# A change to a kernel

A Trainium2 kernel in raw Bass. Each change is traced through the code before it is run; then its result is given, and at the end why.

## The inputs

From the reference program:

~~~python
D_MODEL = 1024
BATCH = 1
SEQ = 512
DEPTH = 1
GRID_W = 64
CTX_LEN = 256
D_MIX = D_MODEL
RET_DIM = 64
RET_WIDTH = D_MIX // 2
RET_HEADS = RET_WIDTH // RET_DIM
RWKV_DIM = 64
RWKV_WIDTH = D_MIX - RET_WIDTH
RWKV_HEADS = RWKV_WIDTH // RWKV_DIM
DECAY_LORA = 64
ICLR_LORA = 64
GATE_LORA = 128
CHUNK = 128
CONV_W = 3
N_EXPERTS = 16
EC_CAPACITY = 2
D_EXPERT = D_MODEL
ROPE_BASE = 10000.0
NORM_EPS = 1e-6
RWKV_GN_EPS = 64e-5
RET_COLS = 5 * RET_WIDTH
RWKV_SPLITS = (RWKV_WIDTH, RWKV_WIDTH, RWKV_WIDTH, DECAY_LORA, DECAY_LORA, ICLR_LORA, GATE_LORA, GATE_LORA)
RWKV_COLS = sum(RWKV_SPLITS)
D_IN = RET_COLS + RWKV_COLS
DEPTH_2 = 2
N_MIXERS = 3
HEAD_DIM = 64
EPS = 1e-6
NEG_INF = -1e30
A_HEADS = D_MODEL // HEAD_DIM
A_WINDOWS = (128, 512, 2048)
A_DILATIONS = (1, 4, 16)
A_GROUPS = len(A_WINDOWS)
ROPE_THETA = 500000.0
ROPE_DIMS = HEAD_DIM // 4
B_CONV_WIDTH = 3
C_Q_HEADS = D_MODEL // HEAD_DIM
C_KV_HEADS = 4
C_THETA = 10000.0
Q_BLOCK = 128
D_FF = 4 * D_MODEL
def setup_inputs(seed=0):
    out = dict(first_inputs(seed))
    for name, value in second_inputs(seed + 1).items():
        if name != "x":
            out[name + "_2"] = value
    return out
def setup_inputs(seed=0):
    import zlib
    import numpy as np
    out = dict(_drawn_inputs(seed))
    spreads = {}
    factors = {'rwkv_lnx_b': 8.0,
     'norm1_2': 2.787,
     'a_q_gain_2': 8.0,
     'a_k_gain_2': 8.0,
     'norm2_2': 3.792}
    for name, (base, spread) in spreads.items():
        noise = np.random.default_rng([zlib.crc32(name.encode()), seed]).standard_normal(out[name].shape)
        drawn = base * np.exp(spread * noise) if base else spread * noise
        out[name] = __import__('jax').numpy.asarray(drawn.astype(out[name].dtype))
    for name, factor in factors.items():
        out[name] = (out[name] * factor).astype(out[name].dtype)
    return out
~~~

## The kernel

This version passes the check below. Parts that the changes do not touch are left out, as marked.

~~~python
from contextlib import ExitStack
import numpy as np
import concourse.bass as bass
from concourse import mybir
F32 = mybir.dt.float32
F32R = mybir.dt.float32r
U32 = mybir.dt.uint32
ALU = mybir.AluOpType
ACT = mybir.ActivationFunctionType
AX = mybir.AxisListType.X
P = 128
D = 1024
KD = D // P
T = 512
TC = 256
TA = T + TC
NT = T // P
NTC = TC // P
HD = 64
CH = 64
# ... lines 21 to 24 left out
RET_H = RET_W // HD
# ... lines 26 to 53 left out
class Stream:
# ... lines 55 to 58 left out
        self.slot, self.before = [], []
# ... lines 60 to 70 left out
    def place(self, pieces, shape, split, n_slot):
        p = len(self.panels)
        s = min(range(n_slot), key=lambda i: self.holder[i])
        self.slot.append(s)
        self.before.append(self.holder[s] if self.counts[s] else -1)
        self.holder[s] = p
        self.counts[s] += 16 * len(pieces)
        self.panels.append(pieces)
        self.landed.append(self.counts[s])
        self.shape.append(shape)
        self.order.append(len(self.split))
        if split:
            self.split.append(p)
# ... lines 84 to 153 left out
def consts():
# ... lines 155 to 157 left out
    out["ident"] = np.eye(P, dtype=f)
# ... lines 159 to 175 left out
    out["rope"] = np.stack([np.cos(ang), np.sin(ang)], 1).astype(f)
# ... lines 177 to 184 left out
    near = np.zeros((P, RET_H, 2, P))
    for d, gap in enumerate((ahead, -ahead)):
        near[:, :, d] = np.where(gap[:, None] >= 0, gamma[None, :, None] ** np.maximum(gap, 0)[:, None], 0)
    out["ret_near"] = near.astype(f)
# ... lines 189 to 201 left out
    out["near"] = np.where(outside, f(-1e30), f(0)).astype(f)
    m1 = np.abs(i[:, None] - i[None]) > 64
    m2 = (i[:, None] % 4) != (i[None] % 4)
    out["stride"] = np.stack([np.where(m1, f(-1e30), f(0)), np.where(m2, f(-1e30), f(0))], 1).astype(f)
# ... lines 206 to 235 left out
def front(nc, g, a, h_all, h_hi, h_lo):
# ... lines 237 to 246 left out
    kept = sem("mod_rows_kept")
# ... lines 248 to 252 left out
    turned = sem("pre_mix_turned")
# ... lines 254 to 267 left out
    with ExitStack() as tmp, nc.Block() as block:
# ... lines 269 to 300 left out
        def _(act):
            act.dma_start(g.ident[:], a["c_ident"]).then_inc(loaded[0], 16)
# ... lines 303 to 328 left out
            for k in range(KD + 1):
                if k < KD:
                    act.wait_ge(turned, KD + k + 1)
# ... lines 332 to 337 left out
        def _(pe):
            def turn(i):
# ... lines 340 to 346 left out
                for j in range(nt):
                    last = nc.tensor.transpose(by_tile(i, nt)[:, j], xn[:, b + j, k * P:(k + 1) * P], g.ident[:])
                last.then_inc(turned, 1)
            pe.wait_ge(loaded[0], 16 * (1 + len(rows[0])))
            nc.tensor.transpose(params[:, 0, :], raw[:, 0, :], g.ident[:]).then_inc(params_turned, 1)
            pe.wait_ge(silu_ready, 1)
            for n in range(n_panel):
                w = st.take(pe)
                if n >= 2:
                    pe.wait_ge(kept, n - 1)
                mod_panel(nc, g, part[n % 2], w, halves).then_inc(st.used, 1)
            pe.wait_ge(loaded[1], 16 * (1 + len(rows[1]) + len(rows[2])))
            for n in (1, 2):
                last = nc.tensor.transpose(params[:, n, :], raw[:, n, :], g.ident[:])
# ... lines 361 to 363 left out
            pe.wait_ge(kept, n_panel)
            for i in range(2 * n_panel):
                h = halves[i % 2]
                last = nc.tensor.transpose(mod_acc[i % 2][:, i // 2, :], mod_rows[h, i // 2, :], g.ident[h, h])
# ... lines 368 to 371 left out
        def _(dve):
            V = nc.vector
            def keep(n):
# ... lines 375 to 377 left out
                last.then_inc(kept, 1)
# ... lines 379 to 405 left out
            for k in range(KD):
                dve.wait_ge(turned, k + 1)
# ... lines 408 to 411 left out
class TokenNorm:
    def __init__(self, nc, g, tmp, name, x, banks, gain, permuted, out=None, shift=None, hi=None, lo=None, xn=None, junk=None):
# ... lines 414 to 422 left out
        self.turned = g.sem(name + "_turned")
# ... lines 424 to 446 left out
    def turn(self, pe):
        flip = lambda k, j: self.nc.tensor.transpose(self.banks[k % 4].rearrange(self.order, j=NT)[:, j], self.xn[:, j, k * P:(k + 1) * P],
                                                     self.g.ident[:])
        for j in range(NT):
            pe.wait_ge(self.scaled, j + 1)
            for k in range(4):
                last = flip(k, j)
                if j == NT - 1:
                    last.then_inc(self.turned, 1)
        for k in range(4, KD):
# ... lines 457 to 459 left out
            last.then_inc(self.turned, 1)
    def round(self, act, k):
        act.wait_ge(self.turned, k + 1)
        self.nc.scalar.activation(self.hi[:, k], self.banks[k % 4], ACT.Copy, scale=self.gain(k)).then_inc(self.rounded, 1)
    def lower(self, dve, k):
        src = self.banks[k % 4]
        if self.hi is None:
            dve.wait_ge(self.turned, k + 1)
# ... lines 468 to 472 left out
class PostNorm:
# ... lines 474 to 488 left out
    def spread_out(self, dve):
        self.nc.vector.tensor_tensor(self.diag[:], self.g.ident[:].unsqueeze(1).to_broadcast([P, KD, P]),
# ... lines 491 to 529 left out
def retention_inputs(nc, g, hT, q_tok, k_tok, v_tok, gates, rope, loads):
# ... lines 531 to 538 left out
    with ExitStack() as tmp, nc.Block() as block:
# ... lines 540 to 571 left out
        def rotate(dve, x):
            v = x[:, :, :].rearrange("p t (h d) -> p t h d", d=HD)
            x1, x2 = v[:, :, :, 0:32], v[:, :, :, 32:64]
            cos, sin = (rope[:, i].unsqueeze(2).to_broadcast([P, NT, RET_H, 32]) for i in range(2))
# ... lines 576 to 610 left out
def retention_states(nc, g, q_tok, k_tok, v_tok, qT, kT, S, fade, hop):
    sem = g.sem
    turned = sem("ret_turned")
# ... lines 614 to 619 left out
    with ExitStack() as tmp, nc.Block() as block:
# ... lines 621 to 624 left out
        def _(pe):
            def turn(n):
# ... lines 627 to 629 left out
                for t in range(NT):
                    src = q_tok[:, t] if x == "q" else k_tok[:, NTC + t]
                    last = nc.tensor.transpose(acc[n % 2][:, t, :], src[:, hp * P:(hp + 1) * P], g.ident[:])
                last.then_inc(turned, 1)
# ... lines 634 to 645 left out
        def _(act):
            for n, (x, hp) in enumerate(jobs):
                act.wait_ge(turned, n + 1)
# ... lines 649 to 683 left out
def retention(nc, g, qT, kT, v_tok, gates, S, near, reach, latT):
# ... lines 685 to 688 left out
    applied = sem("ret_applied")
# ... lines 690 to 698 left out
    with ExitStack() as tmp, nc.Block() as block:
# ... lines 700 to 711 left out
        def _(act):
            g.stream.round_until(act, g.stream.taken + 2)
            for hp in range(4):
                act.wait_ge(applied, hp + 1)
# ... lines 716 to 725 left out
        def _(pe):
# ... lines 727 to 733 left out
            def apply(hp):
# ... lines 735 to 751 left out
                last.then_inc(applied, 1)
# ... lines 753 to 768 left out
        def _(dve):
            V = nc.vector
            def decay(hp):
                dve.wait_ge(scored, hp + 1)
                if hp:
                    dve.wait_ge(applied, hp)
                for e in range(2):
                    for d in range(2):
                        last = V.tensor_tensor(dec[e][:, :, d], sc[e][:], near[:, 2 * hp + e, d].unsqueeze(1).to_broadcast([P, NT, P]), ALU.mult)
# ... lines 778 to 826 left out
def rwkv_project(nc, g, hT, low, rkv, loads):
# ... lines 828 to 834 left out
    with ExitStack() as tmp, nc.Block() as block:
# ... lines 836 to 843 left out
        def _(pe):
# ... lines 845 to 854 left out
            for hp in range(4):
# ... lines 856 to 859 left out
                elif hp == 1:
# ... lines 861 to 1014 left out
def rwkv_scan(nc, g, hp, f, tri):
# ... lines 1016 to 1032 left out
    with ExitStack() as tmp, nc.Block() as block:
# ... lines 1034 to 1060 left out
        eye = lambda h: g.ident[head(h), head(h)]
# ... lines 1062 to 1071 left out
        def _(pe):
            mm = nc.tensor.matmul
            dve = lambda d, job: pe.wait_ge(dve_done[d], dve_jobs.index(job) + 1)
            act = lambda d, job: pe.wait_ge(act_done[d], act_jobs.index(job) + 1)
# ... lines 1076 to 1083 left out
            def run(name, d):
# ... lines 1085 to 1087 left out
                elif name == "SK":
                    for h, s in both_heads(NB // 2):
                        last = mm(cell(d, name, h, s, NB // 2), f.Kh[head(h), d, chunk(s)], f.A[head(h), d, chunk(s)], start=True, stop=True)
                elif name == "SR":
# ... lines 1092 to 1096 left out
                elif name == "KT":
                    dve(d, "SK")
                    last = turn(name, d, f.Kh[:, d])
                elif name == "BT":
                    act(d, "KT")
                    last = turn(name, d, f.Bh[:, d])
                elif name == "AT":
                    dve(d, "N3")
                    last = turn(name, d, f.A[:, d])
                elif name == "M0":
# ... lines 1107 to 1111 left out
                elif name == "AKV":
# ... lines 1113 to 1116 left out
                elif name[0] == "T":
# ... lines 1118 to 1124 left out
                elif name[0] == "M":
# ... lines 1126 to 1132 left out
                elif name[0] == "N":
# ... lines 1134 to 1138 left out
                elif name == "XA":
# ... lines 1140 to 1142 left out
                elif name == "XV":
                    dve(d, "N4")
                    last = product(name, d, MT, WV)
                elif name == "ZA":
# ... lines 1147 to 1149 left out
                elif name == "ZV":
                    act(d, "XV")
                    last = product(name, d, E[LV % 2], XV)
                elif name == "YA":
                    act(d, "ZA")
                    last = product(name, d, MT, T1)
                elif name == "YV":
                    act(d, "ZV")
                    last = product(name, d, MT, ZV)
                elif name == "G":
                    dve(d, "YA")
                    last = product(name, d, XA, Bt)
                elif name == "H":
# ... lines 1163 to 1167 left out
                elif name == "RP":
# ... lines 1169 to 1171 left out
                elif name[0] == "S":
# ... lines 1173 to 1178 left out
                elif name == "Y":
# ... lines 1180 to 1201 left out
        def _(dve):
            V = nc.vector
            mask = lambda i, d, n: tri[:, i, d].unsqueeze(1).to_broadcast([P, n, CH])
            def run(name, d):
                own = lambda job: dve.wait_ge(dve_done[d], dve_jobs.index(job) + 1)
                if name == "MT":
                    own("SB")
                    step.link(dve, V.tensor_tensor(MT[d], AT[d][:], mask(2, d, NB), ALU.mult))
# ... lines 1210 to 1217 left out
                dve.wait_ge(pe_done[d], pe_jobs.index(name) + 1)
                if name in ("SB", "SK"):
                    for b, c in enumerate(halves):
                        last = V.tensor_tensor((AT if name == "SB" else AK)[d][:, c], part(d, name, b), mask(0, d, NB // 2), ALU.mult)
                elif name == "SR":
                    for b, dst in enumerate((RB, RK)):
                        last = V.tensor_tensor(dst[d][:], part(d, name, b, NL), mask(1, d, NL), ALU.mult)
                elif name[0] in "MN":
# ... lines 1226 to 1230 left out
                elif name in ("YA", "YV"):
# ... lines 1232 to 1234 left out
                elif name == "G":
# ... lines 1236 to 1238 left out
                elif name == "H":
# ... lines 1240 to 1242 left out
                elif name == "RP":
# ... lines 1244 to 1246 left out
                elif name[0] == "S":
# ... lines 1248 to 1257 left out
        def _(act):
            def run(name, d):
                act.wait_ge(pe_done[d], pe_jobs.index(name) + 1)
# ... lines 1261 to 1280 left out
        def _(pool):
            for lv in range(1, LV + 1):
                for d in range(2):
                    if lv == 1:
                        pool.wait_ge(dve_done[d], dve_jobs.index("SB") + 1)
                    if lv >= 3:
                        pool.wait_ge(pe_done[d], pe_jobs.index(f"T{lv - 2}") + 1)
                    nc.gpsimd.tensor_tensor(E[lv % 2][d][:], AT[d][:], tri[:, 2 + lv, d].unsqueeze(1).to_broadcast([P, NB, CH]),
                                            ALU.mult).then_inc(pool_done[d], 1)
def rwkv_out(nc, g, hp, f, low, par, latT):
# ... lines 1291 to 1305 left out
    with ExitStack() as tmp, nc.Block() as block:
# ... lines 1307 to 1323 left out
        def _(pe):
# ... lines 1325 to 1338 left out
            for i in range(2 * n_panel):
                h = halves[i % 2]
                last = nc.tensor.transpose(turn[i % 2][:, i // 2], mod_rows[h, i // 2, :], g.ident[h, h])
# ... lines 1342 to 1359 left out
        def _(dve):
# ... lines 1361 to 1384 left out
            elif hp in (0, 3):
# ... lines 1386 to 1449 left out
def project_mixed(nc, g, name, xT, hi, lo, x, x_loads, loads, post_of, norm_of):
# ... lines 1451 to 1459 left out
    with ExitStack() as tmp, nc.Block() as block:
# ... lines 1461 to 1473 left out
        def _(pe):
            for n in range(n_panel):
# ... lines 1476 to 1478 left out
                elif n == 2:
# ... lines 1480 to 1536 left out
def router(nc, g, h2T, w_r, pick, tokrow, tokcol, xsT, selT, spare):
# ... lines 1538 to 1556 left out
    with ExitStack() as tmp, nc.Block() as block:
# ... lines 1558 to 1578 left out
        def _(pe):
            def turn_tokens(i):
# ... lines 1581 to 1583 left out
                for k in range(4):
                    src = h2T[:, 4 * c + k, :].rearrange("c (p j) -> c j p", j=NT)[:, j]
                    last = nc.tensor.transpose(bank[4 + i % 4][:, k * P:(k + 1) * P], src, g.ident[:])
# ... lines 1587 to 1593 left out
            for j in range(NT):
                last = nc.tensor.transpose(half(logit)[:, j], rows[:, j * P:(j + 1) * P], g.ident[0:E_N, 0:E_N])
# ... lines 1596 to 1599 left out
            for j in range(NT):
                last = nc.tensor.transpose(turn[0:E_N, j * P:(j + 1) * P], aff[:, j, :], g.ident[:])
# ... lines 1602 to 1608 left out
            nc.tensor.transpose(logit[:, 0:E_N], idxf[:].rearrange("e a c -> e (a c)"), g.ident[0:E_N, 0:E_N])
            nc.tensor.transpose(logit[:, E_N:2 * E_N], val[:].rearrange("e a c -> e (a c)"), g.ident[0:E_N, 0:E_N]).then_inc(cols_turned, 1)
# ... lines 1611 to 1684 left out
def expert_order():
    order = [("gate_up", e) for e in range(3)]
    for q in range(E_N // 2):
        order += [("gate_up", e) for e in (2 * q + 3, 2 * q + 4) if e < E_N][:1]
        order.append(("down", q))
        order += [("gate_up", 2 * q + 4)] * (2 * q + 4 < E_N)
    return order
def experts(nc, g, xsT, ye):
# ... lines 1693 to 1698 left out
    turned = sem("moe_gate_up_turned")
# ... lines 1700 to 1702 left out
    with ExitStack() as tmp, nc.Block() as block:
# ... lines 1704 to 1709 left out
        gate_up_done = lambda e: p0 + int(ends[order.index(("gate_up", e))])
        down_done = lambda q: p0 + int(ends[order.index(("down", q))])
# ... lines 1712 to 1717 left out
        def _(pe):
# ... lines 1719 to 1732 left out
            def turn_over(e):
                pe.wait_ge(copied, 2 * e + 2)
                for i in range(2):
                    if e:
                        pe.wait_ge(hidden, 2 * (e - 1) + i + 1)
                    for k in range(4):
                        last = nc.tensor.transpose(turn[i][:, k], gu[:, e % 2, 4 * i + k, :], g.ident[:])
                    last.then_inc(turned, 1)
# ... lines 1741 to 1763 left out
        def _(act):
            for e in range(E_N):
                act.wait_ge(st.used, gate_up_done(e))
                if e >= 2:
                    act.wait_ge(turned, 2 * (e - 1))
# ... lines 1769 to 1771 left out
                for i in range(2):
                    act.wait_ge(turned, 2 * e + i + 1)
# ... lines 1774 to 1831 left out
            post.spread_out(dve)
            post.copy_rows(dve)
            for j in range(NT):
                post.take(dve, j, 0, acc[2 * j % 4][:])
                post.mean(dve, j)
                post.take(dve, j, 1, acc[(2 * j + 1) % 4][:])
                if j:
                    norm.mean(dve, j - 1)
                post.add(dve, j, x, norm.x_ready)
                if j:
                    norm.scale(dve, j - 1)
            norm.mean(dve, NT - 1)
            norm.scale(dve, NT - 1)
            for k in range(KD):
                norm.lower(dve, k)
GH = 8
HALF = GH * HD
N_GROUP = 6
# ... lines 1850 to 1856 stand in the diff
    for n in range(N_GROUP):
        per = 2 if n % 3 == 0 else 1
        for u in range(4 * per):
            s = PER_GROUP * (n + 1) + 2 + 2 * u if n + 1 < N_GROUP else LAST_STARTS[u]
            units.append((n, u // per, u % per, s))
    return units
def dilated(nc, g, f, groups, acc, spill, tables, restore, moves, num, md, o_tok, o_hi, o_lo):
    sem, st = g.sem, g.stream
    p0 = st.taken
    filled = sem("a_filled")
    emptied = sem("a_emptied")
    meaned = sem("a_mean_ready")
    rooted = sem("a_root_ready")
    normed = sem("a_normed")
    tables_loaded = sem("a_tables_loaded")
    q_turned, k_turned = sem("a_q_turned"), sem("a_k_turned")
    q_written, k_written = sem("a_q_written"), sem("a_k_written")
    scored = sem("a_scored")
# ... lines 1875 to 1877 left out
    turned = sem("a_turned")
    copied = sem("a_turned_copied")
    applied = sem("a_applied")
    kept = sem("a_kept")
    shifted, weighed = sem("a_shifted"), sem("a_weights_ready")
    out_ready = sem("a_out_ready")
    o_turned = sem("a_o_turned")
    o_rounded = sem("a_o_rounded")
    o_lowered = sem("a_o_lowered")
    step = Tally(sem("a_steps"))
    spilled, restored, num_moved, md_moved = spill[1], restore[2], moves[0][2], moves[1][2]
    moved = 8 * len(moves)
    units = dilated_units()
    group_units = [[u for u, unit in enumerate(units) if unit[0] == n] for n in range(N_GROUP)]
    is_near = lambda n: n % 3 == 0
    flat = lambda x: x.rearrange("p j t -> p (j t)")
    near_queries = lambda x: x.rearrange("p (i c) t -> p i (c t)", i=2)
    by_query = lambda n, x: near_queries(x) if is_near(n) else x
# ... lines 1896 to 1901 stand in the diff
        pv = tmp.enter_context(nc.psum_tensor("a_pv", [P, 2, NT, HD], F32))
        k_bank = pv[:].rearrange("p e j d -> p (e j d)")
        top = tmp.enter_context(nc.sbuf_tensor("a_top", [P, NT, GH], F32))
        wt = tmp.enter_context(nc.sbuf_tensor("a_wt", [P, 3, NT, GH], F32))
        wd = tmp.enter_context(nc.sbuf_tensor("a_wd", [P, 3, NT, GH], F32))
        every = lambda x, n: x.unsqueeze(1).to_broadcast([P, n, NT, x.shape[2]])
        low, den = md[:, :, :, 0], md[:, :, :, 1]
        wide = lambda x: x.unsqueeze(3).to_broadcast([P, NT, x.shape[2], HD])
        @block.sync
        def _(sp):
            sp.dma_start(spill[0], f.x).then_inc(spilled, 16)
            for dst, src in tables:
                sp.dma_start(dst, src).then_inc(tables_loaded, 16)
            st.load_until(sp, p0 + 11)
            sp.wait_ge(kept, 4)
            for dst, src, landed in moves:
                sp.dma_start(dst, src).then_inc(landed, 16)
            st.load_until(sp, p0 + 29)
            sp.wait_ge(kept, 16)
# ... lines 1921 to 1929 left out
        def _(pe):
            w = None
            tp_free, pv_free = None, None
            def project(m):
                nonlocal w
                part, r, j = m // NT // 2, m // NT % 2, m % NT
                n = m // PER_GROUP
# ... lines 1937 to 1940 left out
                if m >= N_SLOT:
                    if j == 0:
                        pe.wait_ge(o_lowered, 4)
                    left = lambda a, i: (o_hi, o_lo)[a][0][:, i, j * P:(j + 1) * P]
# ... lines 1945 to 1950 left out
                elif r:
                    last.then_inc(filled, 1)
            def turn_in(n, hp):
# ... lines 1954 to 1959 left out
                for j in range(NT):
                    last = nc.tensor.transpose(tp[:, j], f.q[:, j, c], g.ident[:])
# ... lines 1962 to 1965 left out
                for j in range(NT):
                    last = nc.tensor.transpose(k_bank[:, j * P:(j + 1) * P], f.k[:, j, c], g.ident[:])
                last.then_inc(k_turned, 1)
                pv_free = (k_written, 4 * n + hp + 1)
            def score(u):
                n, hp, i, s = units[u]
                near = is_near(n)
# ... lines 1973 to 1976 left out
                for i, j in enumerate(tiles(u)):
                    first = j * P if near else HALO + j * P
                    if not near:
                        pieces = [(j, j + 1)]
                    else:
                        pieces = [(j - 1, j + 1)] if j else [(NT - 1, NT), (0, 1)]
                    c = 0
                    for lo, hi in pieces:
                        for e in range(2):
                            d = slice(HD * e, HD * (e + 1))
                            last = nc.tensor.matmul(by_query(n, sc[e][:])[:, i, c:c + (hi - lo) * P], f.qT[d, hp, first:first + P],
                                                    f.kT[d, hp, lo * P:hi * P], start=True, stop=True)
                        c += (hi - lo) * P
                last.then_inc(scored, 1)
            def turn(u, e):
                nonlocal tp_free
                n = 2 * u + e
# ... lines 1994 to 2000 stand in the diff
                nonlocal pv_free
                n, hp, i, s = units[u]
                near = is_near(n)
                pe.wait_ge(copied, 2 * u + e + 1)
                if i == 0:
                    pe.wait_ge(*pv_free)
                h = slice((2 * hp + e) * HD, (2 * hp + e + 1) * HD)
                n_key = 2 if near else 1
                for i, j in enumerate(tiles(u)):
                    for c in range(n_key):
                        last = nc.tensor.matmul(pv[:, e, j], f.pT[e][:, n_key * i + c], groups[n].v[:, (j + c - 1) % NT if near else j, h],
                                                start=(c == 0), stop=(c == n_key - 1))
                last.then_inc(applied, 1)
                if e and u + 1 == len(units) or e and units[u + 1][0:2] != (n, hp):
                    pv_free = (kept, 4 * n + hp + 1)
            def turn_out(c):
                nonlocal tp_free
# ... lines 2018 to 2020 left out
                for j in range(NT):
                    last = nc.tensor.transpose(tp[:, j], o_tok[:, j, c * P:(c + 1) * P], g.ident[:])
                last.then_inc(o_turned, 1)
                tp_free = (o_lowered, c + 1)
            def turn_last(c):
# ... lines 2026 to 2030 left out
                for j in range(NT):
                    last = nc.tensor.transpose(sc[c % 2][:, j], o_tok[:, j, c * P:(c + 1) * P], g.ident[:])
                last.then_inc(o_turned, 1)
            for m in range(N_TIME):
                if m < N_SLOT + NT:
                    project(m)
                for n in range(N_GROUP):
                    t = m - (PER_GROUP * (n + 1) if n + 1 < N_GROUP else LAST_TURN)
# ... lines 2039 to 2050 left out
                if OUT_FIRST <= m < OUT_FIRST + 4:
                    turn_out(m - OUT_FIRST)
                if m - 7 in LAST_STARTS:
                    turn_last(LAST_STARTS.index(m - 7))
        @block.scalar
        def _(act):
            def empty(m):
# ... lines 2058 to 2061 left out
                if n and j == 0:
                    if part % 3 == 0:
                        act.wait_ge(q_turned, 4 * n)
                    elif part % 3 == 1:
                        act.wait_ge(k_turned, 4 * n)
                    elif n >= 2:
                        act.wait_ge(applied, 2 * (group_units[n - 2][-1] + 1))
                if j + 1 < NT:
                    act.wait_ge(filled, (NT - 1) * part + j + 1)
                else:
                    act.wait_ge(st.used, p0 + m // NT + 1)
                nc.scalar.copy((f.q, f.k, groups[n].v)[part % 3][:, j, :], flat(acc[j][:])).then_inc(emptied, 1)
            def root(i):
                act.wait_ge(meaned, i + 1)
                nc.scalar.activation(f.rt[:, i % 2], f.ms[:, i % 2], ACT.Sqrt).then_inc(rooted, 1)
            def write_q(n, hp):
                act.wait_ge(q_turned, 4 * n + hp + 1)
                if is_near(n):
                    nc.scalar.copy(f.qT[:, hp, 0:HALO], flat(tp[:])[:, T - HALO:T])
                nc.scalar.copy(f.qT[:, hp, HALO:HALO + T], flat(tp[:])).then_inc(q_written, 1)
            def exps(u, e):
                n, hp, i, s = units[u]
# ... lines 2084 to 2090 stand in the diff
                n = 2 * u + e
                act.wait_ge(turned, n + 1)
                if n >= 2:
                    act.wait_ge(applied, n - 1)
                nc.scalar.copy(f.pT[e][:], tp[:]).then_inc(copied, 1)
            def weigh(i, x):
                act.wait_ge(shifted, i + 1)
                nc.scalar.activation(x, x, ACT.Exp).then_inc(weighed, 1)
            def round_out(half, c):
                act.wait_ge(o_turned, 4 * half + c + 1)
                nc.scalar.copy(o_hi[half][:, c], flat((sc[c % 2] if half else tp)[:])).then_inc(o_rounded, 1)
            st.round_until(act, p0 + 2)
            for m in range(N_TIME):
                for u, (n, hp, i, s) in enumerate(units):
                    if m == s + 4:
                        copy(u, 0)
                    if m == s + 5:
                        copy(u, 1)
                for n in range(N_GROUP):
                    t = m - (PER_GROUP * (n + 1) if n + 1 < N_GROUP else LAST_TURN)
# ... lines 2111 to 2126 left out
                if m == PAIR_WEIGHTS:
                    weigh(1, wt[:, 0:2])
                for i in range(2):
                    if m == LAST_WEIGHTS[i]:
                        weigh(2 + i, wd[:, 0:2, :, 4 * i:4 * i + 4])
                if OUT_FIRST <= m < OUT_FIRST + 4:
                    round_out(0, m - OUT_FIRST)
                if m - 7 in LAST_STARTS:
                    round_out(1, LAST_STARTS.index(m - 7))
        @block.gpsimd
        def _(pool):
            st.reduce_until(pool, p0 + 38)
        @block.vector
        def _(dve):
            V = nc.vector
            def write_k(n, hp):
                dve.wait_ge(k_turned, 4 * n + hp + 1)
                V.tensor_copy(f.kT[:, hp, :], k_bank).then_inc(k_written, 1)
            def maxima(u, e):
                n, hp, i, s = units[u]
# ... lines 2147 to 2156 stand in the diff
                V.tensor_reduce(groups[n].md[:, js[0]:js[-1] + 1, 0, h], x, AX, ALU.max, negate=True).then_inc(maxed, 1)
            by_pair = lambda x: x.rearrange("p j e d -> p e j d")
            def keep(n, hp):
                dve.wait_ge(applied, 2 * (group_units[n][(hp + 1) * len(group_units[n]) // 4 - 1] + 1))
                V.tensor_copy(by_pair(groups[n].num[:, :, 2 * hp:2 * hp + 2, :]), pv[:]).then_inc(kept, 1)
            def mean(i):
                n = i // 2
                x = (f.q, f.k)[i % 2]
                sq = groups[n].sq
                if i == 6:
                    dve.wait_ge(num_moved, moved)
                    dve.wait_ge(md_moved, moved)
                dve.wait_ge(emptied, NT * (3 * n + i % 2 + 1))
                step.link(dve, V.tensor_tensor(sq, x, x, ALU.mult))
                step.link(dve, V.tensor_reduce(f.ms[:, i % 2], sq.rearrange("p j (h d) -> p j h d", d=HD), AX, ALU.add))
                V.tensor_scalar(f.ms[:, i % 2], f.ms[:, i % 2], 1.0 / HD, EPS, ALU.mult, ALU.add).then_inc(meaned, 1)
            def scale(i):
                x = (f.q, f.k)[i % 2]
# ... lines 2175 to 2184 left out
            def rotate(i):
                n = i // 2
                sq = groups[n].sq
# ... lines 2188 to 2190 left out
                cos, sin = (groups[n].rope[:, c].unsqueeze(2).to_broadcast([P, NT, GH, 8]) for c in range(2))
# ... lines 2192 to 2197 left out
            def first_shift():
                dve.wait_ge(num_moved, moved)
                dve.wait_ge(md_moved, moved)
                dve.wait_ge(exped, 2 * (group_units[2][-1] + 1))
# ... lines 2202 to 2206 left out
                step.link(dve, V.tensor_tensor(wd[:], wt[:], den, ALU.mult))
                step.link(dve, V.tensor_tensor(top[:], wd[:, 0], wd[:, 1], ALU.add))
                step.link(dve, V.tensor_tensor(top[:], top[:], wd[:, 2], ALU.add))
                step.link(dve, V.reciprocal(top[:], top[:]))
                step.link(dve, V.tensor_tensor(wt[:], wt[:], every(top[:], 3), ALU.mult))
            def weight(i):
                dve.wait_ge(kept, 12)
                step.link(dve, V.tensor_tensor(num[:, i], num[:, i], wide(wt[:, i]), ALU.mult))
            def first_sum():
                step.link(dve, V.tensor_tensor(num[:, 0], num[:, 0], num[:, 1], ALU.add))
                V.tensor_tensor(o_tok.rearrange("p j (h d) -> p j h d", d=HD), num[:, 0], num[:, 2], ALU.add).then_inc(out_ready, 1)
                dve.wait_ge(out_ready, 1)
            def pair_shift():
                dve.wait_ge(num_moved, 2 * moved)
                dve.wait_ge(md_moved, 2 * moved)
                dve.wait_ge(exped, 2 * (group_units[4][-1] + 1))
                step.link(dve, V.tensor_tensor(top[:], low[:, 0], low[:, 1], ALU.min))
# ... lines 2224 to 2234 stand in the diff
            def last_shift(i):
                h = slice(4 * i, 4 * i + 4)
                dve.wait_ge(maxed, 2 * (group_units[5][2 * i + 1] + 1))
                step.link(dve, V.tensor_tensor(wt[:, 0, :, h], top[:, :, h], low[:, 2, :, h], ALU.min))
                step.mark(V.tensor_tensor(wd[:, 0, :, h], wt[:, 0, :, h], top[:, :, h], ALU.subtract))
                V.tensor_tensor(wd[:, 1, :, h], wt[:, 0, :, h], low[:, 2, :, h], ALU.subtract).then_inc(shifted, 1)
                step.settle(dve)
            def last_weights(i):
                h = slice(4 * i, 4 * i + 4)
                dve.wait_ge(weighed, 3 + i)
                dve.wait_ge(exped, 2 * (group_units[5][2 * i + 1] + 1))
                step.mark(V.tensor_tensor(wt[:, 0, :, h], wd[:, 0, :, h], wt[:, 2, :, h], ALU.mult))
                step.mark(V.tensor_tensor(wt[:, 1, :, h], wd[:, 1, :, h], den[:, 2, :, h], ALU.mult))
                step.settle(dve)
                step.link(dve, V.tensor_tensor(wt[:, 0, :, h], wt[:, 0, :, h], wt[:, 1, :, h], ALU.add))
                step.link(dve, V.reciprocal(wt[:, 0, :, h], wt[:, 0, :, h]))
                step.link(dve, V.tensor_tensor(wd[:, 0:2, :, h], wd[:, 0:2, :, h], every(wt[:, 0, :, h], 2), ALU.mult))
                step.link(dve, V.tensor_tensor(num[:, 0, :, h], num[:, 0, :, h], wide(wd[:, 0, :, h]), ALU.mult))
            def keep_last(hp):
                h = slice(2 * hp, 2 * hp + 2)
                dve.wait_ge(applied, 2 * (group_units[5][hp] + 1))
                weights = wd[:, 1, :, h].rearrange("p j e -> p e j").unsqueeze(3).to_broadcast([P, 2, NT, HD])
                V.tensor_tensor(by_pair(num[:, 2, :, h]), pv[:], weights, ALU.mult).then_inc(kept, 1)
                dve.wait_ge(kept, 21 + hp)
                out = o_tok.rearrange("p j (h d) -> p j h d", d=HD)[:, :, h]
                V.tensor_tensor(out, num[:, 0, :, h], num[:, 2, :, h], ALU.add).then_inc(out_ready, 1)
            def reduce_out(half, c):
                dve.wait_ge(o_rounded, 4 * half + c + 1)
                V.tensor_tensor(o_lo[half][:, c], flat((sc[c % 2] if half else tp)[:]), o_hi[half][:, c].bitcast(F32),
                                ALU.subtract).then_inc(o_lowered, 1)
            for m in range(N_TIME):
                for n in range(N_GROUP):
                    t = m - (PER_GROUP * (n + 1) if n + 1 < N_GROUP else LAST_TURN)
                    if 0 <= t < 4:
                        write_k(n, t)
                for u, (n, hp, i, s) in enumerate(units):
# ... lines 2271 to 2281 stand in the diff
                            do(i)
                if m == FIRST_WEIGHTS:
                    first_shift()
                if m == FIRST_WEIGHTS + 1:
                    first_weights()
                for i in range(3):
                    if m == FIRST_WEIGHTS + 2 + i:
                        weight(i)
                if m == FIRST_WEIGHTS + 6:
                    first_sum()
                if m == PAIR_WEIGHTS:
                    pair_shift()
# ... lines 2294 to 2314 stand in the diff
def mlp_order():
    NP, quarters = D // PW, FF // D
    order = [(1, 0, n) for n in range(NP)]
    for q in range(quarters):
        if q + 1 < quarters:
            order.append((1, q + 1, 0))
        order += [(2, q, n) for n in range(NP)]
        if q + 1 < quarters:
            order += [(1, q + 1, n) for n in range(1, NP)]
    return order
def mlp(nc, g, nm, yT, x, norm_of=None, store=None):
    sem, st = g.sem, g.stream
    p0 = st.taken
    NP = D // PW
    order = mlp_order()
    positive = sem(nm + "_relu_ready")
    squared = sem(nm + "_squared")
    rounded = sem(nm + "_rounded")
# ... lines 2333 to 2335 left out
    with ExitStack() as tmp, nc.Block() as block:
        hid = tmp.enter_context(nc.sbuf_tensor(nm + "_hid", [P, 2, KD, T], F32))
        hid_lo = g.twin(nm + "_hid_lo", [P, 2, KD, T], F32R)
# ... lines 2339 to 2405 left out
        def _(dve):
            V = nc.vector
            for t, (kind, q, n) in enumerate(order):
# ... lines 2409 to 2418 left out
                elif n % 2:
# ... lines 2420 to 2525 left out
def program(nc, a, out):
    with ExitStack() as ctx:
        g = Buffers()
        g.sb = lambda n, s, dt=F32: ctx.enter_context(nc.sbuf_tensor(n, s, dt))
        g.sb_in = lambda stack, n, s, dt=F32: stack.enter_context(nc.sbuf_tensor(n, s, dt))
        g.passing = []
        def sem(name):
            g.passing.append(nc.alloc_semaphore(name=name))
# ... lines 2534 to 2538 left out
        def twin(name, shape, dtype, side="left"):
            size = 4 * int(np.prod(shape[1:]))
            return nc.alloc_sbuf_tensor_at(name, shape, dtype, offset=nc.sbuf_base - size if side == "left" else nc.sbuf_top)
        g.twin = twin
        g.sem = sem
        lasting = lambda n: ctx.enter_context(nc.semaphore(n))
        g.ident = g.sb("ident", [P, P])
# ... lines 2546 to 2558 left out
        ring_lo = g.twin("weight_ring_lo", [P, SLOTS, KD * PW], F32R)
        g.weight_hi = g.sb("weight_hi", [P, 2, KD * PW], F32R)
        g.weight_spare = g.twin("weight_hi_spare", [P, 2 * KD * PW], F32)
# ... lines 2562 to 2570 left out
        for hp in range(4):
# ... lines 2572 to 2586 left out
        for half in range(2):
            for grp in range(3):
                for part in range(3):
                    c0 = (grp * 3 + part) * D + half * 512
# ... lines 2591 to 2606 left out
        with ExitStack() as first:
            latT = g.sb_in(first, "latT", [P, KD, T])
            lat_lo = g.twin("latT_lo", [P, KD, T], F32R)
            with ExitStack() as mix:
                h_all = mix.enter_context(nc.sbuf_tensor("hT", [P, KD, TA], F32, side="right"))
                h_lo = g.twin("hT_lo", [P, KD, TA], F32R, "right")
# ... lines 2613 to 2615 left out
                with ExitStack() as ret:
# ... lines 2617 to 2623 left out
                    near = latT[:, 4:8].rearrange("p k t -> p (k t)").rearrange("p (h d t) -> p h d t", h=RET_H, d=2)
                    reach = latT[:, 2:4].rearrange("p k t -> p (k t)").rearrange("p (h d t) -> p h d t", h=4, d=2)
                    with ExitStack() as tmp:
                        q_tok = g.sb_in(tmp, "ret_q", [P, NT, RET_W])
                        k_tok = g.sb_in(tmp, "ret_k", [P, NTC + NT, RET_W])
                        with ExitStack() as turns:
                            rope = g.sb_in(turns, "ret_rope_tab", [P, 2, NT, 32])
                            retention_inputs(nc, g, hT, q_tok, k_tok, v_tok, gates, rope,
                                             [(rope[:], a["c_rope"]), (hop[:], a["c_ret_hop"]), (fade[:], a["c_ret_fade"]),
                                              (near, a["c_ret_near"]), (reach, a["c_ret_reach"])])
                        retention_states(nc, g, q_tok, k_tok, v_tok, qT, kT, states, fade, hop)
                    retention(nc, g, qT, kT, v_tok, gates, states, near, reach, latT)
# ... lines 2636 to 2660 left out
            x_spare = g.twin("x_spare", [P, 2, NT, D // 2], F32)
            lat_hi = g.sb_in(first, "latT_hi", [P, KD, T], F32R)
            lat_spare = g.twin("latT_hi_spare", [P, KD, T], F32)
# ... lines 2664 to 2682 left out
                                      [(w_r[:], a["w_router"].rearrange("(k p) e -> p k e", p=P)), (pick[:], a["c_pick"]),
                                       (tokrow[:], a["c_tokrow"]), (tokcol[:], a["c_tokcol"])], post_mix, pre_ffn)
                    retire()
                    router(nc, g, h2T, w_r, pick, tokrow, tokcol, xsT, selT, lat_hi[:])
                ye = g.sb_in(moe, "moe_ye", [P, E_N // 2, D])
                experts(nc, g, xsT, ye)
                row = g.sb_in(moe, "post_ffn_row", [P, D])
                def normed(name, gain, layer, permuted):
                    c0 = g.col[gain] + KD * layer
                    return lambda t, banks, **spare: TokenNorm(nc, g, t, name, x, banks, lambda k: g.cols[:, c0 + k:c0 + k + 1], permuted,
                                                               hi=lat_hi, lo=lat_lo, **spare)
                norm1 = normed("norm1_0", "norm1", 0, False)
                scatter(nc, g, ye, selT, x,
                        lambda t, banks: PostNorm(nc, g, t, "post_ffn", g.post[:, 1], xsT[:, 0:NT], row, banks),
                        lambda t, banks: norm1(t, banks, xn=xsT[:, NT:2 * NT]))
            retire()
            yT = (lat_hi[:], lat_lo[:])
            with ExitStack() as att:
# ... lines 2701 to 2712 stand in the diff
                o_tok = g.sb_in(att, "a_o_tok", [P, NT, HALF])
                md = g.sb_in(att, "a_max_den", [P, 3, NT, 2, GH])
                near_md = g.sb_in(att, "a_near_max_den", [P, NT, 2, GH])
                f.s = [g.sb_in(att, f"a_s{i}", [P, NT, P]) for i in range(4)]
                f.pT = [g.sb_in(att, f"a_pT{i}", [P, NT, P]) for i in range(2)]
                f.ms, f.rt = (g.sb_in(att, "a_" + n, [P, 2, NT, GH]) for n in ("ms", "rt"))
# ... lines 2719 to 2730 stand in the diff
                    moves += [(num[rows, 0].rearrange("p j h d -> p j (h d)"), near_num[lo:hi, j].rearrange("p h d -> p (h d)"), num_moved),
                              (md[rows, 0].rearrange("p j w h -> p j (w h)"), near_md[lo:hi, j].rearrange("p w h -> p (w h)"), md_moved)]
                groups = [Buffers() for _ in range(6)]
                for n, grp in enumerate((0, 1, 2, 0, 1, 2)):
# ... lines 2735 to 2741 stand in the diff
                dilated(nc, g, f, groups, banks, (x_kept, x_spilled), tables, (x[:], x_kept, x_restored), moves, num, md, o_tok[:], o_hi, o_lo)
                flat = num[:].rearrange("p g j h d -> p (g j h d)")
                project_rows(nc, g, "a_wo", lambda i, k: (o_hi, o_lo)[i][k // 4][:, k % 4], x, normed("norm2_0", "norm2", 0, True),
                             x_after=(x_restored, 16), begun=banks,
                             xn=flat[:, 0:NT * D].rearrange("p (j d) -> p j d", j=NT), junk=flat[:, NT * D:6 * D].rearrange("p (j d) -> p j d", j=2))
            retire()
            mlp(nc, g, "mlp0", yT, x, normed("norm1_1", "norm1", 1, False))
            retire()
            with ExitStack() as tmp:
                z_hi = g.sb_in(tmp, "gc_z_hi", [P, KD, T], F32R)
                z_lo = g.sb_in(tmp, "gc_z_lo", [P, KD, T], F32R)
                gated_conv(nc, g, yT, z_hi, z_lo)
                project_rows(nc, g, "b_wout", lambda i, k: (z_hi, z_lo)[i][:, k], x, normed("norm2_1", "norm2", 1, True))
            retire()
            mlp(nc, g, "mlp1", yT, x, store=(output_stored, by_token(out)))
_FLAT = {"x": (T, D), "c": (D,), "ctx": (TC, D), "w_mod": (D, 6 * D), "b_mod": (6 * D,), "norm_gains": (4 * D,),
         "w_in": (D, RET_COLS + RW_COLS), "rwkv_conv": (3, RW_COLS), "rwkv_w0": (2 * RW_W,), "rwkv_w2": (P, RW_W),
# ... lines 2759 to 2783 left out
~~~

## The check

Each version is built for the chip and then run in the instruction-level simulator with its race detector on. The run must end, and the outputs must be finite and agree with the reference within bounds. A version can fail by a data race, a semaphore race, a deadlock, NaN or inf, wrong values, a read of memory that it has not written, or a refusal by the build. The simulator fills memory that was never written with NaN and refuses most reads of bytes that still belong to an earlier tile.

## Change 1, to the kernel above

~~~diff
--- before.py
+++ after.py
@@ -1850,7 +1850,7 @@
 PER_GROUP = 6 * NT
 N_SLOT = N_GROUP * PER_GROUP
 LAST_TURN = N_SLOT - 4
-LAST_STARTS = [LAST_TURN + t for t in (1, 2, 4, 6)]
+LAST_STARTS = [LAST_TURN + t for t in (1, 2, 3, 4)]
 N_TIME = N_SLOT + 14
 def dilated_units():
     units = []
@@ -1896,6 +1896,8 @@
     def tiles(u):
         n, hp, i, s = units[u]
         return range(2 * i, 2 * i + 2) if is_near(n) else range(NT)
+    last_unit = group_units[-1][0]
+    tile_of = lambda k: f.s[k % 4] if k < 2 * last_unit else (f.s + f.s_last)[k - 2 * last_unit]
     with ExitStack() as tmp, nc.Block() as block:
         sc = [tmp.enter_context(nc.psum_tensor(f"a_sc{i}", [P, NT, P], F32)) for i in range(2)]
         tp = tmp.enter_context(nc.psum_tensor("a_tp", [P, NT, P], F32))
@@ -1994,7 +1996,7 @@
                 pe.wait_ge(*tp_free)
                 pe.wait_ge(exped, n + 1)
                 for c in range(NT):
-                    last = nc.tensor.transpose(tp[:, c], f.s[n % 4][:, c], g.ident[:])
+                    last = nc.tensor.transpose(tp[:, c], tile_of(n)[:, c], g.ident[:])
                 last.then_inc(turned, 1)
                 tp_free = (copied, n + 1)
             def apply(u, e):
@@ -2084,7 +2086,7 @@
                 h = 2 * hp + e
                 act.wait_ge(maxed, 2 * u + e + 1)
                 for i, j in enumerate(tiles(u)):
-                    x = by_query(n, f.s[(2 * u + e) % 4][:])[:, i]
+                    x = by_query(n, tile_of(2 * u + e)[:])[:, i]
                     last = nc.scalar.activation(x, x, ACT.Exp, bias=groups[n].md[:, j, 0, h:h + 1], accum_out=groups[n].md[:, j, 1, h:h + 1])
                 last.then_inc(exped, 1)
             def copy(u, e):
@@ -2147,10 +2149,13 @@
                 h = 2 * hp + e
                 k = 2 * u + e
                 js = tiles(u)
-                x = by_query(n, f.s[k % 4][:])
+                x = by_query(n, tile_of(k)[:])
                 dve.wait_ge(scored, u + 1)
-                if k >= 4:
+                if 4 <= k < 2 * last_unit:
                     dve.wait_ge(turned, k - 3)
+                elif k >= 2 * last_unit:
+                    dve.wait_ge(turned, 2 * last_unit)
+                    dve.wait_ge(applied, 2 * last_unit)
                 m = groups[n].mask[:, js[0]:js[-1] + 1] if is_near(n) else groups[n].mask.unsqueeze(1).to_broadcast([P, NT, P])
                 V.tensor_tensor(x, by_query(n, sc[e][:]), m, ALU.add).then_inc(masked, 1)
                 dve.wait_ge(masked, k + 1)
@@ -2224,11 +2229,12 @@
                 V.tensor_tensor(wt[:, 0:2], every(top[:], 2), low[:, 0:2], ALU.subtract).then_inc(shifted, 1)
             def pair_weights():
                 dve.wait_ge(weighed, 2)
-                dve.wait_ge(kept, 20)
                 step.link(dve, V.tensor_tensor(wd[:, 0:2], wt[:, 0:2], den[:, 0:2], ALU.mult))
                 step.link(dve, V.tensor_tensor(wt[:, 2], wd[:, 0], wd[:, 1], ALU.add))
             def pair_sum(i):
                 if i < 2:
+                    if i:
+                        dve.wait_ge(kept, 20)
                     step.link(dve, V.tensor_tensor(num[:, i], num[:, i], wide(wt[:, i]), ALU.mult))
                 else:
                     step.link(dve, V.tensor_tensor(num[:, 0], num[:, 0], num[:, 1], ALU.add))
@@ -2271,11 +2277,11 @@
                     if m == s + 6 and (u + 1 == len(units) or units[u + 1][0:2] != (n, hp)):
                         if n + 1 < N_GROUP:
                             keep(n, hp)
-                        else:
-                            keep_last(hp)
                     if m == s + 1:
                         maxima(u, 0)
                         maxima(u, 1)
+                if OUT_FIRST <= m < OUT_FIRST + 4:
+                    reduce_out(0, m - OUT_FIRST)
                 for i in range(2 * N_GROUP):
                     for slot, do in zip(norm_slots(i), (mean, scale, rotate)):
                         if m == slot:
@@ -2294,21 +2300,22 @@
                 if m == PAIR_WEIGHTS + 1:
                     pair_weights()
                 for i in range(3):
-                    if m == PAIR_WEIGHTS + 1 + i:
+                    if m == PAIR_SUMS[i]:
                         pair_sum(i)
                 for i in range(2):
                     if m == LAST_WEIGHTS[i]:
                         last_shift(i)
                     if m == LAST_WEIGHTS[i] + 1:
                         last_weights(i)
-                if OUT_FIRST <= m < OUT_FIRST + 4:
-                    reduce_out(0, m - OUT_FIRST)
+                if m - 5 in LAST_STARTS:
+                    keep_last(LAST_STARTS.index(m - 5))
                 if m - 7 in LAST_STARTS:
                     reduce_out(1, LAST_STARTS.index(m - 7))
 FIRST_WEIGHTS = 3 * PER_GROUP + 21
-PAIR_WEIGHTS = 5 * PER_GROUP + 14
-OUT_FIRST = 5 * PER_GROUP + 14
-LAST_WEIGHTS = (LAST_TURN + 5, LAST_TURN + 8)
+PAIR_WEIGHTS = 5 * PER_GROUP + 10
+PAIR_SUMS = (PAIR_WEIGHTS + 1, PAIR_WEIGHTS + 5, PAIR_WEIGHTS + 9)
+OUT_FIRST = 5 * PER_GROUP + 13
+LAST_WEIGHTS = (LAST_TURN + 5, LAST_TURN + 7)
 def norm_slots(i):
     first = PER_GROUP * (i // 2) + 8 * (i % 2 + 1)
     return (first, first + 1, first + 2) if i == 2 * N_GROUP - 1 else (first, first + 2, first + 4)
@@ -2701,12 +2708,12 @@
                 f = Buffers()
                 f.yT = yT
                 v = [g.sb_in(att, "a_v0", [P, NT, HALF])]
-                o_hi = [g.twin("a_o_hi0", [P, 4, T], F32R)]
+                f.s_last = [v[0][:, j].rearrange("p (c t) -> p c t", c=NT) for j in range(NT)]
                 near_num = g.sb_in(att, "a_near_num", [P, NT, GH, HD])
                 o_lo = [g.twin("a_o_lo0", [P, 4, T], F32R)]
                 v.append(g.sb_in(att, "a_v1", [P, NT, HALF]))
                 f.qT = g.sb_in(att, "a_qT", [P, 4, HALO + T])
-                o_hi.append(g.twin("a_o_hi1", [P, 4, T], F32R))
+                o_hi1 = g.twin("a_o_hi1", [P, 4, T], F32R)
                 f.kT = g.sb_in(att, "a_kT", [P, 4, T])
                 o_lo.append(g.twin("a_o_lo1", [P, 4, T], F32R))
                 num = g.sb_in(att, "a_num", [P, 3, NT, GH, HD])
@@ -2719,12 +2726,14 @@
                 f.q, f.k = x_spare[:, 0], x_spare[:, 1]
                 f.gains = gains = g.sb_in(att, "a_gains", [P, 6, HD])
                 rope = g.sb_in(att, "a_rope", [P, 2, 2, NT, 8])
-                near = g.sb_in(att, "a_near", [P, NT, 2 * P])
                 stride = g.sb_in(att, "a_stride", [P, 2, P])
+                near = g.sb_in(att, "a_near", [P, 2 * NT, 2 * P])
+                o_hi = [g.twin("a_o_hi0", [P, 4, T], F32R), o_hi1]
+                near = near[:, 0:NT]
                 spread = lambda n: a[n].rearrange("(o n) -> o n", o=1).to_broadcast([P, 3 * HD])
                 tables = [(gains[:, 0:3].rearrange("p g d -> p (g d)"), spread("a_q_gain_2")),
                           (gains[:, 3:6].rearrange("p g d -> p (g d)"), spread("a_k_gain_2")),
-                          (rope[:, 0], a["c_rope2"]), (rope[:, 1], a["c_rope_near"]), (near[:], a["c_near"]), (stride[:], a["c_stride"])]
+                          (rope[:, 0], a["c_rope2"]), (rope[:, 1], a["c_rope_near"]), (near, a["c_near"]), (stride[:], a["c_stride"])]
                 moves = []
                 for j, lo, hi, first in ((0, 0, HALO, T - HALO), (0, HALO, P, 0), (1, 0, P, HALO), (2, 0, P, HALO + P), (3, 0, P, HALO + 2 * P)):
                     rows = slice(first // NT, (first + hi - lo) // NT)
@@ -2735,7 +2744,7 @@
                     groups[n].v = v[n % 2]
                     groups[n].sq = (near_num[:] if grp == 0 else num[:, grp]).rearrange("p j h d -> p j (h d)")
                     groups[n].rope = rope[:, 1 if grp == 0 else 0]
-                    groups[n].mask = near[:] if grp == 0 else stride[:, grp - 1]
+                    groups[n].mask = near if grp == 0 else stride[:, grp - 1]
                     groups[n].num, groups[n].md = (near_num[:], near_md[:]) if grp == 0 else (num[:, grp], md[:, grp])
                 f.x = x[:]
                 banks = [att.enter_context(nc.psum_tensor(f"a_o{i}", [P, NT, P], F32)) for i in range(NT)]
~~~

### Trace

1. The hunks, in order.
 - `LAST_STARTS` goes from 141, 142, 144, 146 to 141, 142, 143, 144 (`LAST_TURN` = 140, `PER_GROUP` = 24, `N_TIME` = 158).
 - `tile_of(k)` replaces `f.s[k % 4]` in `turn`, `exps` and `maxima`. The groups have 8, 4, 4, 8, 4, 4 units, so `last_unit` = 28 and k = 56..63 uses `f.s + f.s_last`.
 - `maxima` waits on `turned` and `applied` >= 56 when k >= 56.
 - The `kept` >= 20 wait moves from `pair_weights` into `pair_sum(1)`.
 - `keep_last` moves to s+5 after `last_weights`. `reduce_out(0, ...)` moves ahead of the norm jobs.
 - `PAIR_WEIGHTS` = 130, `PAIR_SUMS` = (131, 135, 139), `OUT_FIRST` = 133, `LAST_WEIGHTS` = (145, 147).
 - `f.s_last` views `v[0]`. `o_hi[0]` becomes a twin of `near`, which doubles to [P, 8, 256] and is allocated after `stride`.

2. Indexing. k = 55 gives `f.s[3]`, k = 56 gives `f.s[0]`, k = 60 gives `f.s_last[0]` and k = 63 gives `f.s_last[3]`. Each `v[0][:, j]` is 512 elements viewed as [P, 4, 128], the shape of `f.s`. Group 5 is not near, so `by_query` returns the view unchanged. The operands stay F32 in SBUF and each lies inside `v[0]`.

3. Does `f.s_last` overwrite live values? `groups[n].v = v[n % 2]` gives `v[0]` to groups 0, 2 and 4, and group 5 reads `v[1]`. Unit 27 is the last of group 4, and its two `apply` calls bring `applied` to 56. `dve.wait_ge(applied, 2 * last_unit)` is exactly that. The last writer of `v[0]` is `empty` for group 4, which precedes those applies. `f.s[0..3]` were last read by `turn` of k = 52..55, covered by `turned` >= 56. Every score tile in group 5 has its own buffer, so dropping the k-3 wait is sound. `maxima` writes the tile in full before `exps` and `turn` read it.

4. `o_hi[0]` over `near`. The twin takes 4·4·512 = 8192 bytes ending at `sbuf_base`, and `near` is 8·256·4 = 8192 bytes, the tensor just allocated, so they coincide. Could `round_out(0, 0)` overwrite a mask still in use? Group 3's `maxima` run at m = 99..113, while `out_ready` reaches 1 at m = 99, so that semaphore alone does not order them. On TensorE, however, `turn_out(0)` at 133 follows unit 27's `turn`, which waits `exped`. That follows `maxed`, and the vector engine raises it after those mask reads were waited on through `masked`. The Trainium skill's TensorE page says matmuls complete in program order, so `o_turned` implies the mask reads are over. The upper half of `near` is written by `round_out` before any read.

5. Space. The old `o_hi[0]` twin cost nothing, so growth is 4 KiB per partition from `near`. The total cannot be formed because lines 2546-2558, among others, are left out. No printed line shows it over the limit.

6. The pair jobs. `pair_shift` at 130 waits `exped` >= 56. `maxima(27)` ran at 129 (s = 128). The scalar engine's `weigh(1)` stands at m = 130 and waits on `pair_shift`, so `exps(27, ...)` must come no later than 130 in that stream. The slot of `exps` is in left-out lines 2111-2126; it lies between `maxima` at s+1 and `copy` at s+4. At s+2 the order closes, at s+3 it would hang. The printed lines do not decide this.

7. The removed wait. `pair_weights` reads `wt` and `den` only: `den[:, 1]` is ordered by `exped` >= 56, `den[:, 0]` by `md_moved`. `pair_sum(0)` touches `num[:, 0]`, ordered by `num_moved` in `pair_shift`. `pair_sum(1)` at 135 reads `num[:, 1]`, which `keep(4, 3)` completes at s+6 = 134, and the moved wait covers it. `pair_sum(2)` at 139 precedes `last_shift(0)` at 145, the next writer of `wt[:, 0]`.

8. Outputs of the first half. `turn_out(c)` at 133..136 uses `tp`. `turn_out(1)` waits `o_lowered` >= 1, raised by `reduce_out(0, 0)` at 133 on the vector engine. `keep(4, 3)` at 134 needs unit 27's applies. `apply(27, 0)` needs `kept` 19, from `keep(4, 2)` at 132, and no later vector job. `o_lo[0]` covers `near_num`, whose moves `pair_shift` waited for at 130, before 133.

9. Does `reduce_out(0, 3)` at 136, now ahead of `mean(11)` at 136, close a cycle? It waits `round_out(0, 3)`, which ends the scalar engine's m = 136. If `root(11)` stood there too it would wait for `mean(11)`. `norm_slots(11)` = (136, 137, 138) lets `root` sit at 136 or 137, and its call is also in left-out lines. At 137 there is no cycle. This remains a second unseen dependency.

10. The tail. `copy(28, 0)` is at 145, then `copy(28, 1)` and `copy(29, 0)` at 146, `copy(29, 1)` and `copy(30, 0)` at 147, `copy(30, 1)` and `copy(31, 0)` at 148, `copy(31, 1)` at 149: k ascends. `copy(30, 0)` needs `applied` >= 59, so `apply(29, 0)`, so `kept` 21 from `keep_last(0)` at 146. That follows `last_weights(0)` at 146, which needs `exped` 60 and `weighed` 3, issued before `copy(30, 0)` on the scalar side. `copy(31, 0)` needs `applied` >= 61, so `kept` 22 from `keep_last(1)` at 147.

11. Weights per head. `last_weights(0)` fills heads 0-3 for `keep_last(0)` and `keep_last(1)` at 146 and 147. `last_weights(1)` at 148 precedes `keep_last(2)` at 148 and `keep_last(3)` at 149. Its `exped` 64 needs `maxima(31)`, at 145. `weigh(3)` at 147 stands behind `copy(30, 0)`, which depends on `keep_last(0)` and no later vector job. No cycle.

12. `turn_last(0)` at 148 writes `sc[0]`, after the last score at 144. `o_hi[1]` and `o_lo[1]` lie over `qT` and `kT`. `round_out(1, 0)` waits on that transpose, which follows every score in TensorE order, so those bytes are free. `turn_last(2)` comes after `reduce_out(1, 0)` at 148, which stands behind `keep_last(2)`. The latter waits on unit 30's applies, which precede `turn_last(2)` at 150 on TensorE.

13. Weighing. Every printed buffer reuse closes: the riskiest new one, score tiles over `v[0]`, is closed by `dve.wait_ge(applied, 2 * last_unit)`. The doubts are two unseen slots, `exps` and `root(11)`, either of which could make a hang. `exps` at s+2 and `root` one slot after `mean` fit the chosen constants. The forecast is a pass, with deadlock as the main alternative.

Verdict before the run: it passes the check (chance of passing: 65 in 100).

### Result

The version passed the check. It also gave the right result on a Trainium2 chip.

## Why change 1 passed

A near version deadlocked:

~~~text
DeadlockException: Deadlock detected!
simulate(): machine quiescent with 46 timeline(s) still parked — deadlock:
  core 0 I-14915: parked on SemWait { wait: SyncWait { sync_type: semaphore, id: 110, ant_name: Some("panels_used"), wait_mode: sem_ge_imm, wait_value: Some(274), wait_reg: None }, receive_overhead_ns: 0 }
  core 0 I-17735: parked on SemWait { wait: SyncWait { sync_type: semaphore, id: 134, ant_name: Some("a_turned_copied"), wait_mode: sem_ge_imm, wait_value: Some(56), wait_reg: None }, receive_overhead_ns: 29 }
~~~

From that version to this one:

~~~diff
--- before.py
+++ after.py
@@ -2278,9 +2278,9 @@
                         if n + 1 < N_GROUP:
                             keep(n, hp)
-                        else:
-                            keep_last(hp)
                     if m == s + 1:
                         maxima(u, 0)
                         maxima(u, 1)
+                if OUT_FIRST <= m < OUT_FIRST + 4:
+                    reduce_out(0, m - OUT_FIRST)
                 for i in range(2 * N_GROUP):
                     for slot, do in zip(norm_slots(i), (mean, scale, rotate)):
@@ -2308,6 +2308,6 @@
                     if m == LAST_WEIGHTS[i] + 1:
                         last_weights(i)
-                if OUT_FIRST <= m < OUT_FIRST + 4:
-                    reduce_out(0, m - OUT_FIRST)
+                if m - 5 in LAST_STARTS:
+                    keep_last(LAST_STARTS.index(m - 5))
                 if m - 7 in LAST_STARTS:
                     reduce_out(1, LAST_STARTS.index(m - 7))
@@ -2315,5 +2315,5 @@
 PAIR_WEIGHTS = 5 * PER_GROUP + 10
 PAIR_SUMS = (PAIR_WEIGHTS + 1, PAIR_WEIGHTS + 5, PAIR_WEIGHTS + 9)
-OUT_FIRST = 5 * PER_GROUP + 12
+OUT_FIRST = 5 * PER_GROUP + 13
 LAST_WEIGHTS = (LAST_TURN + 5, LAST_TURN + 7)
 def norm_slots(i):
~~~

The easiest place to break is the start of the output turns, on `tp` and the scalar engine's program order. The `turn` of k = 55 sets `tp_free = (copied, 56)`. The next printed user of `tp` is `turn_out(0)`. `copy(27, 1)` supplies 56 at m = s + 5 = 133, because unit 27 has s = 128.

In the near version `OUT_FIRST` is 132. The scalar engine then issues `round_out(0, 0)` at the end of m = 132, before `copy(27, 1)`. `round_out(0, 0)` waits `o_turned` >= 1, which `turn_out(0)` supplies, and TensorE needs `copied` at 56 first. Each waits for the other. I-17735, parked on `a_turned_copied` >= 56, matches this: likely the wait ahead of `turn_out(0)` (its lines are left out). The `panels_used` >= 274 wait is likely downstream; the message names no engine for it.

`OUT_FIRST = 5 * PER_GROUP + 13` gives 133. The copies stand at the top of the scalar loop body and `round_out` at its end, so `copy(27, 1)` precedes it. The rule comes from the code: waits on one engine's stream block everything behind them. The moves of `reduce_out` and `keep_last` do not touch this cycle; their separate effect was not run.

The trace in hindsight. The forecast was right, but the trace passed the decisive place without testing it. Step 8 sets `turn_out` at 133..136 and gives only `turn_out(1)`'s wait on `o_lowered`; it never tests `turn_out(0)` against `copied` >= 56 and `copy(27, 1)` at 133. Step 7's "reads `wt` and `den` only" is false: `pair_weights` also reads `wd[:, 0]` and `wd[:, 1]`, which it has just written; the ordering claim stands. The other numbers recount.

Steps 6 and 9 rested on left-out lines for the slots of `exps` and `root(11)`, and step 13 guessed them; the pass settles that neither forms a hang in this version. Step 5's open space total is settled by the build.

To carry over. When a change moves the first use of a shared PSUM tile earlier, check in the consuming engine's printed order that the job releasing the tile's previous contents comes before the job that waits for its new contents.
